# A change to a kernel

A Trainium2 kernel in Tile. Each change is traced through the code before it is run; then its result is given, and at the end why.

## The inputs

From the reference program:

~~~python
D_MODEL = 2048
BATCH = 1
SEQ = 256
DEPTH = 1
DEC_BATCH = 8
DEC_SEQ = 4
PAST_LEN = 2048
PAGE_SIZE = 128
EXPAND = 2
D_MIX = EXPAND * D_MODEL
D_RET = D_MIX // 2
D_RWKV = D_MIX - D_RET
RET_HEADS = 8
RET_HEAD_DIM = D_RET // RET_HEADS
RWKV_HEAD_DIM = 64
RWKV_HEADS = D_RWKV // RWKV_HEAD_DIM
DECAY_LORA = max(32, int(round(1.8 * math.sqrt(D_RWKV) / 32)) * 32)
A_LORA = DECAY_LORA
RET_CHUNK = 128
ROPE_THETA = 10000.0
NORM_EPS = 1e-6
GN_EPS = 1e-5
RWKV_GN_EPS = 64e-5
RET_Q = 0
RET_K = RET_Q + D_RET
RET_V = RET_K + D_RET
RET_G = RET_V + D_RET
RW_R = RET_G + D_RET
RW_K = RW_R + D_RWKV
RW_V = RW_K + D_RWKV
RW_G = RW_V + D_RWKV
RW_WD = RW_G + D_RWKV
RW_AD = RW_WD + DECAY_LORA
N_IN = RW_AD + A_LORA
N_SHIFT = 3 * D_RWKV + DECAY_LORA + A_LORA
kernel_name = 'hymba_retention_rwkv7_adaln_step'
_first_inputs = setup_inputs
_narrow_inputs = setup_inputs
~~~

The reference program's inputs, by name, type and shape:

~~~text
x_prompt: float32 [1, 256, 2048]
x_sample: float32 [8, 4, 2048]
c_prompt: float32 [1, 2048]
c_sample: float32 [8, 2048]
state_ret: float32 [1, 8, 8, 256, 256]
state_rwkv: float32 [1, 8, 32, 64, 64]
state_shift: float32 [1, 8, 2048]
norm_w: float32 [1, 2048]
w_ada: float32 [1, 2048, 6144]
b_ada: float32 [1, 6144]
w_in: float32 [1, 2048, 16576]
mu_shift: float32 [1, 6336]
w0_decay: float32 [1, 2048]
w2_decay: float32 [1, 96, 2048]
a0: float32 [1, 2048]
a2: float32 [1, 96, 2048]
k_k: float32 [1, 2048]
k_a: float32 [1, 2048]
r_k: float32 [1, 32, 64]
ln_x_w: float32 [1, 2048]
ln_x_b: float32 [1, 2048]
w_out: float32 [1, 4096, 2048]
final_norm_w: float32 [2048]
~~~

## The kernel

This version passes the check below. Parts that the changes do not touch are left out, as marked.

~~~python
import math
from contextlib import ExitStack
import numpy as np
import concourse.bass as bass
import concourse.tile as tile
from concourse import mybir
from concourse._compat import with_exitstack
F32 = mybir.dt.float32
F32R = mybir.dt.float32r
AF = mybir.ActivationFunctionType
ALU = mybir.AluOpType
AX = mybir.AxisListType
PSUM = bass.MemoryType.PSUM
P = 128
D = 2048
KT = D // P
TP = 256
NB = 8
TS = 4
NS = NB * TS
NR = TP + NS
C_PREV = 0
C_PR = NB
C_SM = NB + TP
NH = NB + NR
# ... lines 26 to 31 left out
CH = 32
HB = CH // 2
NC = TP // CH
LAMBDA = math.exp(-0.5)
def _consts():
# ... lines 37 to 45 left out
    pos = np.concatenate([np.arange(TP), np.tile(2048 + np.arange(TS), NB)]).astype(np.float32)
# ... lines 47 to 51 left out
    s, t = p[:, None] % CH, np.arange(CH)[None, :]
    same = (s // TS) == (t // TS)
    add("mwkv", np.concatenate([s < t, s <= t, (s < t) & same, (s <= t) & same], axis=1))
# ... lines 55 to 69 left out
    add("eps", np.concatenate([epsp, epss[:, None, :]], axis=1).transpose(0, 2, 1))
# ... lines 71 to 76 left out
    add("hl", np.stack(cols, axis=1))
    add("m16", (p[:, None] % 32) >= 16)
    add("amask", (p[:, None] % 64) < 32)
    add("bmask", (p[:, None] % CH) // TS == np.arange(NB)[None, :])
# ... lines 81 to 84 left out
    return np.concatenate([a for _, a in parts], axis=1), where
# ... lines 86 to 96 left out
):
# ... lines 98 to 100 left out
    MUL, ADD, SUB = ALU.mult, ALU.add, ALU.subtract
# ... lines 102 to 104 left out
    pacc = ctx.enter_context(tc.tile_pool(name="pacc", bufs=3, space=PSUM))
    ptp = ctx.enter_context(tc.tile_pool(name="ptp", bufs=3, space=PSUM))
    pch = ctx.enter_context(tc.tile_pool(name="pch", bufs=2, space=PSUM))
    yp = ctx.enter_context(tc.tile_pool(name="yp", bufs=1))
    mx = ctx.enter_context(tc.tile_pool(name="mx", bufs=1))
    rw_ctx = ctx.enter_context(ExitStack())
    rwp = rw_ctx.enter_context(tc.tile_pool(name="rw", bufs=1))
    hp_ctx = ctx.enter_context(ExitStack())
    hp_ = hp_ctx.enter_context(tc.tile_pool(name="hp", bufs=1, side="right"))
    def tps(name):
# ... lines 115 to 120 stand in the diff
        V.scalar_tensor_tensor(out=out, in0=in0, scalar=scalar, in1=in1, op0=op0, op1=op1)
    def ts(eng, out, in0, s1, s2, op0, op1=None):
        if op1 is None:
            eng.tensor_scalar(out=out, in0=in0, scalar1=s1, scalar2=None, op0=op0)
        else:
            eng.tensor_scalar(out=out, in0=in0, scalar1=s1, scalar2=s2, op0=op0, op1=op1)
    def act(out, in_, func, scale=1.0, bias=0.0):
        S.activation(out=out, in_=in_, func=func, bias=bias, scale=scale)
    c9 = lambda t: t.rearrange("p (c t) -> p c t", t=CH)
    bb = lambda t: t.rearrange("p (b t) -> p b t", t=TS)
    r128 = lambda ap: ap.rearrange("a (n f) -> (a n) f", f=P)
    quad = lambda h, i: slice(64 * h + 32 * i, 64 * h + 32 * i + 32)
    hs2 = [slice(0, 64), slice(64, 128)]
    ha2 = [slice(0, 32), slice(64, 96)]
    cst0 = cp.tile([P, CFIRST], F32, name="cst0")
    cst1 = cp.tile([P, CONSTS.shape[1] - CFIRST], F32, name="cst1")
    def K(name):
        o, n = CW[name]
        return cst0[:, o:o + n] if o < CFIRST else cst1[:, o - CFIRST:o - CFIRST + n]
    idn = K("ident")
# ... lines 141 to 146 left out
    modS = rwp.tile([P, 32, 9], F32, tag="on", name="modS")
# ... lines 148 to 152 left out
    HS = rwp.tile([P, KT, 9], F32, tag="itmp", name="HS")
# ... lines 154 to 164 left out
    def account(eng, cost):
        c = cur[0]
        t = max([clk[eng], clk["PE"]] + [v if e != eng else v - LAT + c.dep for e, v in c.done.items() if eng != "PE"])
        clk[eng] = t + cost
        if eng == "PE":
            recent.append((t, cost * weight[0]))
        c.done[eng] = t + cost + LAT
    def free(ap):
        n = 1
# ... lines 174 to 180 stand in the diff
        small[0] = n < 128
        weight[0] = 0.3 if m <= 64 and kk <= 64 and n <= 64 else 1.0
# ... lines 183 to 192 stand in the diff
            return (free(k["out"]) / 0.96 + 128) * 1e-3
        return (free(k["in_"] if name == "tensor_reduce" else a[1] if name == "bn_stats" else (k["out"] if "out" in k else a[0])) / 0.96 + 62) * 1e-3
    def c_act(name, a, k):
        return (free(k["out"] if "out" in k else a[0]) * 0.94 + 100) * 1e-3
    def c_pool(name, a, k):
        n = free(k["out"] if "out" in k else a[0])
        if k.get("op") == ALU.pow:
            pow_end[0] = max(clk["POOL"], cur[0].ready()) + n * 0.182
        return (n * (182 if k.get("op", k.get("op0")) == ALU.pow else 2.2) + 70) * 1e-3
# ... lines 202 to 210 left out
    V, S = Eng("DVE", nc.vector, c_dve), Eng("ACT", nc.scalar, c_act)
    G, T = Eng("POOL", nc.gpsimd, c_pool), Eng("PE", nc.tensor, c_pe)
# ... lines 213 to 215 left out
    SP = 99
    SPC = 1.2
# ... lines 218 to 224 left out
    def spawn(gen, delay=0):
        active.append([gen, Ctx(), clk["PE"] + 0.7 * delay, None, None])
# ... lines 227 to 234 left out
    PART, CHAIN = "part", "chain"
# ... lines 236 to 263 left out
    def flag(name):
        flags[name] = cur[0].ready()
    def wait(*names):
        while not all(n in flags for n in names):
            yield
        cur[0].done["flag"] = max(flags[n] for n in names)
        yield
    def pace(us=0.7):
        cur[0].done["DMA"] = clk["PE"] + us
        yield
# ... lines 274 to 289 left out
    ADA_TAGS = ("b4", "vkt", "s0b", "s0b", "AR", "BKt", "SC", "BK", "UV", "XR")
    class Block:
        def __init__(self, src, slots, after=None, before=None, is_split=True, width=512):
            self.src, self.slots, self.after = src, slots, ({} if after is None else after)
# ... lines 294 to 296 left out
        def load(self):
            if self.tag is None:
                self.raw = wp.tile([P, 512], F32, tag="raw", name="raw", bufs=RAW)
            else:
                self.raw = mx.tile([P, 1024], F32, tag=self.tag, name="raw", bufs=ADA_TAGS.count(self.tag))
            k = self.src.shape[0] // P
            load(out=self.raw[:, :self.width].rearrange("p (k c) -> p k c", k=k),
                 in_=self.src.rearrange("(k p) c -> p k c", p=P))
            self.there = dma(self.width * 1.43e-3)
        def prep(self, step, slack=False):
# ... lines 307 to 309 left out
            a = slice(0, self.width)
            old, cur[0] = cur[0], Ctx()
            if step == 0:
                self.hi = wp.tile([P, 512], F32R, tag="hi", name="whi", bufs=SPL)
                S.copy(self.hi[:, a], self.raw[:, a])
            else:
                self.lo = wp.tile([P, 512], F32R, tag="lo", name="wlo", bufs=SPL)
                pool = clk["DVE"] > clk["PE"] + VC and pool_free() < clk["PE"] + PB
                tt(G if pool else V, self.lo[:, a], self.raw[:, a], self.hi[:, a].bitcast(F32), SUB)
                self.free = cur[0].ready()
            cur[0] = old
    def wblocks(src, ncol, kgroups, widths, rhs, n, evacs, before=None, spare=None, kc=2, merge=True):
# ... lines 322 to 324 left out
        for ki, k0 in enumerate(kgroups):
            slots, after = [], {}
            blk = Block(src[k0 * P:(k0 + kc) * P], slots, after, before if ki == 0 else None, width=kc * ncol)
# ... lines 328 to 337 left out
            def slot(part, ki=ki):
                for b, k, j, k2, kind in part:
                    w, o = widths[j], sum(widths[:j])
                    first = k == kgroups[0] and kind == 0
                    if first:
                        pool, tag = {"ch": (pch, "ch"), "tp": (ptp, "tp")}.get(spare[j] if spare else "", (pacc, "acc"))
                        accs[j] = pool.tile([P, 512], F32, tag=tag, name="acc2" if spare else "acc")
                    a = slice(k2 * ncol + o, k2 * ncol + o + w)
                    rh, rl = rhs(k)
                    mm(accs[j][:w, :n], (b.lo if kind == 2 else b.hi)[:, a], rl if kind == 1 else rh,
# ... lines 348 to 403 left out
    def ada_blocks(n):
        out, box = [], {}
        per = 4 if n < 16 else 2
        nb = KT // per
        for kb in range(nb):
# ... lines 409 to 413 left out
            def slot(kb=kb, blk=blk):
                k0 = per * kb
                if k0 == 0 or per == 2 and kb % 2 == 0:
                    box["ps"] = tps("adaps")
                ps = box["ps"]
                for k in range(k0, k0 + per):
                    mm(ps[32 * (k % 4):32 * (k % 4) + 32, 0:256], cT[:, 9 * k:9 * k + 32],
# ... lines 421 to 438 left out
        def fin(t):
# ... lines 440 to 444 left out
            src = ps2[:, 0:32].rearrange("p (f i) -> p f i", f=2)[:, :, 0:9]
# ... lines 446 to 455 left out
    c9h = [mx.tile([9, 1024], F32, tag=t, name="c9") for t in ("AR", "BKt")]
# ... lines 457 to 466 left out
    xs, ssr = yf[0:NS, 2 * D:3 * D], yf[0:NB, 3 * D:4 * D]
# ... lines 468 to 486 left out
        th = mx.tile([9, 1024], F32, tag="SC", name="th")
# ... lines 488 to 502 left out
    for i, a in enumerate((xt[0], xt[1], xs)):
        n = a.shape[0]
        for hh, acc in enumerate((st, st2)):
            junk = mx.tile([P, 1024], F32, tag="BK" if hh else "UV", name="junk")
            S.activation(out=junk[:n], in_=a[:, hh * 1024:(hh + 1) * 1024], func=AF.Square, accum_out=acc[:n, i:i + 1])
    tt(G, st, st, st2, ADD)
    ts(G, st, st, 1.0 / D, 1e-6, MUL, ADD)
    tt(G, st, st, nhalf[:, 0:4], ALU.pow)
    for i, a in enumerate((xt[0], xt[1], xs)):
        ts(V, a, a, st[:a.shape[0], i:i + 1], None, MUL)
    ps = tps("pps2")
    T.transpose(ps[:, 0:96], pr2, idn[0:96, 0:96])
# ... lines 515 to 519 left out
    def hnorm(k):
        f = slice(k * P, (k + 1) * P)
        ps = tps("hps")
        T.transpose(ps[:, C_PR:C_PR + P], xt[0][:, f], idn)
        T.transpose(ps[:, C_PR + P:C_PR + 2 * P], xt[1][:, f], idn)
        T.transpose(ps[:, C_SM:C_SM + NS], xs[:, f], idn[0:NS, 0:NS])
        T.transpose(ps[:, 0:NB], ssr[:, f], idn[0:NB, 0:NB])
        hf = rwp.tile([P, NH], F32, tag="wc", name="hf", bufs=2)
        S.copy(hf[:, 0:NB], ps[:, 0:NB])
        ts(V, hf[:, C_PR:C_SM], ps[:, C_PR:C_SM], modS[:, 16 + k, 0:1], modS[:, k, 0:1], MUL, ADD)
        sv = bb(hf[:, C_SM:])
        tt(V, sv, bb(ps[:, C_SM:C_SM + NS]), modS[:, 16 + k, 1:9].unsqueeze(2).to_broadcast([P, NB, TS]), MUL)
        tt(V, sv, sv, modS[:, k, 1:9].unsqueeze(2).to_broadcast([P, NB, TS]), ADD)
        S.copy(Hhi[:, k, :], hf)
        tt(V, Hlo[:, k, :], hf, Hhi[:, k, :].bitcast(F32), SUB)
        G.tensor_copy(HS[:, k, 0:1], hf[:, C_SM - 1:C_SM])
        G.tensor_copy(HS[:, k, 1:9], sv[:, :, TS - 1])
    def h_gen(k):
        yield from wait(("ada", k // 2), ("ada", 8 + k // 2))
        hnorm(k)
        yield
        flag(("h", k))
    def mixed(acc, dst, w, mu, omu):
        act(dst[:w], acc[:w, C_PR:NH], AF.Identity, scale=omu)
# ... lines 544 to 546 left out
        stt(dv[:, :, 0], acc[:w, 0:NB], mu, dv[:, :, 0], MUL, ADD)
    def w_tile(name, tag="wc"):
        return rwp.tile([P, NH], F32, tag=tag, name=name, bufs=2)[:, 0:NR]
    def silu2(dst, ps):
        t = w_tile("sgt")
        act(t, ps, AF.Tanh, scale=0.5)
        act(dst, ps, AF.Copy, scale=0.5)
# ... lines 554 to 557 left out
    def in_group(c0, shift, evacs, before=None, ncol=256, widths=(P, P), spare=None, merge=True):
        return wblocks(w_in[0, :, c0:c0 + ncol], ncol, KG, widths, shift_rhs if shift else plain_rhs,
                       NH if shift else NR, evacs, before, spare, merge=merge)
    def lora_evac(j, acc):
# ... lines 562 to 565 left out
        else:
            flag("lora")
    eps_ = []
    for i in range(2):
        ep = rwp.tile([P, NC, 33], F32, name=f"ep{i}")
        es = rwp.tile([P, NB, 5], F32, name=f"es{i}")
# ... lines 572 to 574 left out
    keep = rwp.tile([P, NR], F32, name="keep")
    V.memset(keep, 1.0)
    V.memset(keep[:, 0:TP:CH], 0.0)
    V.memset(keep[:, TP:NR:TS], 0.0)
    def shift_gen():
        for g in range(4):
            ps = tps("shp")
            for i in range(4):
                T.transpose(ps[0:9, i * P:(i + 1) * P], HS[:, 4 * g + i, :], idn)
            so = mx.tile([9, 512], F32, tag="b4", name="sho")
            S.copy(so, ps[0:9, :])
# ... lines 586 to 589 left out
    def rwkv_blocks(q):
        f0 = 256 * q
        PT = [2 * q, 2 * q + 1]
        B = {"q": q}
# ... lines 594 to 599 left out
        def before():
            if q > 0:
                drain(("bk", q - 1))
            B["w2"] = w2 = rwp.tile([LORA, 2, 256], F32, tag="w2", name="w2")
# ... lines 604 to 606 left out
            B["em"] = rwp.tile([P, 2, NR], F32, tag="em", name="em")
            B["ta"] = rwp.tile([P, 2, NR], F32, tag="ta", name="ta")
            B["dec"] = [rwp.tile([P, 16], F32, tag=f"dec{p}", name="dec", bufs=2) for p in range(2)]
            spawn(lora_gen(), 4)
            spawn(main_gen())
        def load_state():
            spawn(state_gen())
        def state_gen():
            if q > 0:
                yield from wait(("out", q - 1, 0), ("out", q - 1, 1))
            B["s0r"] = []
            for p in range(2):
                s0r = rwp.tile([P, NB, 2, 32], F32, tag=f"s0r{p}", name="s0r")
                for h in range(2):
                    for kh in range(2):
                        for vh in range(2):
                            load(out=s0r[64 * h + 32 * kh:64 * h + 32 * kh + 32, :, vh, :],
# ... lines 624 to 626 left out
                            yield from pace()
                B["s0r"].append(s0r)
            cur[0].done["DMA"] = t
            yield
            flag(("s0r", q))
        def evac(what):
            def f(j, acc):
                if what == "g":
                    silu2(sg[:, j, :], acc[:, :NR])
                else:
                    i = "rkv".index(what)
                    if what != "r" and j == 0:
                        if q > 0:
                            drain(("bps", q - 1))
                        B[what + "w"] = rwp.tile([P, 2, NR], F32, tag=what + "w", name=what + "w")
# ... lines 642 to 644 left out
                if j == 1:
                    flag((what, q))
            return f
        def lora_gen():
# ... lines 649 to 651 left out
            yield from wait("lora")
            if q > 0:
                yield from wait(("bps", q - 1))
            t1s = []
            for p in range(2):
                zps = tps("zps")
                mm(zps[:, 0:NR], w2[:, 0, p * P:(p + 1) * P], twd)
                t1 = w_tile("t1", "wb")
                act(t1, zps[:, 0:NR], AF.Tanh, scale=0.5, bias=w0h(p))
                t1s.append(t1)
                yield
                aps = tps("aps")
                mm(aps[:, 0:NR], w2[:, 1, p * P:(p + 1) * P], tad)
                act(ta[:, p], aps[:, 0:NR], AF.Tanh, scale=0.5, bias=a0h(p))
                yield
            for p in range(2):
# ... lines 668 to 672 left out
                act(ep[:, :, 1:33], c9(la[:, 0:TP]), AF.Exp, scale=-0.5 * LAMBDA)
                act(es[:, :, 1:5], bb(la[:, TP:NR]), AF.Exp, scale=-0.5 * LAMBDA)
                act(em[:, p], la, AF.Exp, scale=0.5 * LAMBDA)
                yield
                V.tensor_copy(B["dec"][p][:, 0:8], ep[:, :, 32])
                V.tensor_copy(B["dec"][p][:, 8:16], es[:, :, 4])
            flag(("la", q))
        def main_gen():
            em, ta = B["em"], B["ta"]
            yield from wait(("k", q))
            kw = B["kw"]
            yield
            if q == 0:
                yield from shift_gen()
            sqs = []
            for p in range(2):
                sq = w_tile("sq", "wa")
                act(sq, kw[:, p], AF.Square, scale=kkc(p))
                sqs.append(sq)
            yield
            yield from head_sum(sqs, lambda p: sqs[p], True)
# ... lines 694 to 697 left out
            yield from wait(("la", q))
            if q > 0:
                yield from wait(("ops", q - 1))
            AR = mx.tile([P, 2, 9, 2, CH], F32, tag="AR", name="AR")
            for p in range(2):
                ep, es = eps_[p]
                stt(AR[:, p, 0:8, 0, :], c9(kkn[p][:, 0:TP]), -1.0, ep[:, :, 0:32], MUL, MUL)
                stt(bb(AR[:, p, 8, 0, :]), bb(kkn[p][:, TP:NR]), -1.0, es[:, :, 0:4], MUL, MUL)
                yield
            kps = []
            for p in range(2):
                kp = w_tile("kp", "wb")
                act(kp, ta[:, p], AF.Identity, scale=kah(p), bias=kaq(p))
# ... lines 711 to 714 left out
            yield from wait(("r", q))
            for p in range(2):
                ep, es = eps_[p]
                tt(V, AR[:, p, 0:8, 1, :], c9(r[:, p, 0:TP]), ep[:, :, 1:33], MUL)
                tt(V, bb(AR[:, p, 8, 1, :]), bb(r[:, p, TP:NR]), es[:, :, 1:5], MUL)
                yield
            BK = mx.tile([P, 2, 9, 2, CH], F32, tag="BK", name="BK")
            for p in range(2):
                stt(BK[:, p, :, 0, :], c9(ta[:, p]), 0.5, c9(em[:, p]), MUL, MUL)
                tt(V, BK[:, p, :, 1, :], c9(kps[p]), c9(em[:, p]), MUL)
                yield
                stt(kps[p], r[:, p], rkc(p), kps[p], MUL, MUL)
            flag(("bk", q))
            BKt = mx.tile([P, 2, 9, 64], F32, tag="BKt", name="BKt")
            SC = mx.tile([P, 2, 9, 64], F32, tag="SC", name="SC")
            UV = mx.tile([P, 2, 9, 64], F32, tag="UV", name="UV")
# ... lines 731 to 781 stand in the diff
            hsh = rwp.tile([P, 2, 9], F32, tag="hsh", name="hsh")
            for p in range(2):
                tq = rwp.tile([P, NR], F32, tag="tq", name="tq")
                V.transpose(tq, src[p])
                V.tensor_reduce(out=hsum[:, p], in_=c9(tq), axis=AX.X, op=ADD)
            for b in range(4):
                V.tensor_copy(hsh[32 * b:32 * b + 32], hsum[32 * (b ^ 1):32 * (b ^ 1) + 32])
            tt(V, hsum, hsum, hsh, ADD)
            if norm:
                ts(V, hsum, hsum, 1e-24, None, ALU.max)
                yield
                tt(G, hsum, hsum, nhalf[:, 0:18].rearrange("p (a c) -> p a c", a=2), ALU.pow)
            yield
            for p in range(2):
                V.transpose(dst(p), hsum[:, p].unsqueeze(2).to_broadcast([P, 9, CH]))
        def bonus_gen(kps):
            vw = B["vw"]
            yield from head_sum(kps, lambda p: yd(p))
            for p in range(2):
                tt(V, yd(p), yd(p), vw[:, p], MUL)
# ... lines 802 to 813 stand in the diff
                yield
            flag(("bkt", q))
        def inv_gen():
            SC = B["SC"]
            cur[0].urgent = False
            zt = B["zt"]
            z = zt[0:32, 0:1024].rearrange("s (t b) -> s t b", b=32)
            xt_ = zt[64:96, 0:1024].rearrange("s (t b) -> s t b", b=32)
            xr_ = zt[0:32, 0:512].rearrange("t (s b) -> t s b", b=32)
            xbf = zt[32:64, 0:1024]
            x3 = xbf.rearrange("b (t s) -> b t s", s=CH)
            diag = zt[32:64].rearrange("b (a r) -> b a r", a=2)[:, :, 0:512].rearrange(
                "b a (t s) -> b a t s", s=CH)[:, :, :, 0:HB]
            itmp = rwp.tile([P, 256], F32, tag="itmp", name="itmp")
            for h in range(2):
                for p in range(2):
                    o = (2 * h + p) * 8
                    S.copy(z[:, :, o:o + 8].rearrange("s t c -> s c t"), SC[64 * h:64 * h + 32, p, 0:8, 0:CH])
# ... lines 832 to 834 left out
            G.memset(x3[:, HB:, 0:HB], 0.0)
            yield
            cur[0].dep = SAME
            for j in range(1, HB - 1):
# ... lines 839 to 841 left out
                tt(V, tv, diag[:, :, j + 1:, j:j + 1].to_broadcast(shape), diag[:, :, j:j + 1, 0:j].to_broadcast(shape), MUL)
# ... lines 843 to 848 left out
            B["WT"] = WT = rwp.tile([P, 2, NC, CH], F32, tag="WT", name="WT")
            MR = rwp.tile([P, 2 * NC, HB], F32, tag="MR", name="MR")
            wv = WT.rearrange("s p c t -> s (p c) t")
            yield
            for h in range(2):
                S.copy(MR[ha2[h]], xr_[:, :, 16 * h:16 * h + 16].rearrange("t s b -> t b s"))
            for h in range(2):
                S.copy(wv[ha2[h]], xt_[:, :, 16 * h:16 * h + 16].rearrange("s t b -> s b t"))
            yield PART
            ps = tps("iva")
            for i in range(2 * NC):
                for a in ha2:
                    mm(ps[a, HB * i:HB * i + HB], SC[a, i // NC, i % NC, 0:CH], MR[a, i, :])
            S.copy(itmp[0:32], ps[0:32, 0:256])
            V.tensor_copy(itmp[64:96], ps[64:96, 0:256])
            yield PART
            ps = tps("ivb")
            for i in range(2 * NC):
                for a in ha2:
                    mm(ps[a.start:a.start + HB, HB * i:HB * i + HB], itmp[a, HB * i:HB * i + HB], wv[a, i, HB:])
            for a in ha2:
                a = slice(a.start, a.start + HB)
                V.tensor_copy(wv[a, :, HB:], ps[a, 0:256].rearrange("s (i t) -> s i t", t=HB))
            yield
            flag(("inv", q))
        def chain_gen():
            AR, BKt, UV, XR, WT, dec = B["AR"], B["BKt"], B["UV"], B["XR"], B["WT"], B["dec"]
            St, SP = [None, None], [None, None]
            cur[0].urgent = False
            chs = [pch.tile([P, 512], F32, tag="ch", name="ch") for p in range(2)]
            yield PART
# ... lines 880 to 898 stand in the diff
                        ts(V, sn, chs[p][:, 128:192], d, None, MUL)
                    else:
                        stt(sn, chs[p][:, 128:192], d, SP[p], MUL, ADD)
                    St[p] = sn
                    if c < NC - 1:
                        sp = rwp.tile([P, 64], F32, tag=f"SP{p}", name=f"SP{p}")
                        ts(V, sp, sn, dec[p][:, c + 1:c + 2], None, MUL)
                        SP[p] = sp
                yield CHAIN
            sos = []
            for p in range(2):
                so = rwp.tile([P, 64], F32, tag=f"SP{p}", name="so")
                V.transpose(so, St[p])
                sos.append(so)
            spawn(so_gen(sos), 3)
            cur[0].urgent = False
        def so_gen(sos):
            for p in range(2):
                for h in range(2):
                    for kh in range(2):
# ... lines 919 to 921 left out
                                  "p (vh k) -> p vh k", k=32))
                        yield from pace()
        def state_out(p, s0r):
            for h in range(2):
                for kh in range(2):
                    for vh in range(2):
                        store(out=rwkv_s[0, :, 2 * PT[p] + h, 32 * vh:32 * vh + 32,
                                         32 * kh:32 * kh + 32].rearrange("b v k -> v b k"),
                              in_=s0r[64 * h + 32 * kh:64 * h + 32 * kh + 32, :, vh, :])
# ... lines 931 to 989 stand in the diff
                    V.bn_stats(bst[:, 9 * p + c], XR[:, p, c, :])
                yield
            mean, dif, var = gst[:, 0], gst[:, 1], gst[:, 2]
            tt(V, mean, bst[:, :, 1], bst[:, :, 4], ADD)
            tt(V, dif, bst[:, :, 1], bst[:, :, 4], SUB)
            tt(V, var, bst[:, :, 2], bst[:, :, 5], ADD)
            tt(V, dif, dif, dif, MUL)
            stt(var, dif, 16.0, var, MUL, ADD)
            ts(V, mean, mean, 0.5, None, MUL)
            yield
            ts(G, var, var, 1.0 / 64, 64e-5, MUL, ADD)
            tt(G, var, var, nhalf[:, 0:18], ALU.pow)
            yield
            for p in range(2):
                tt(V, XR[:, p], XR[:, p], gst[:, 0, 9 * p:9 * p + 9].unsqueeze(2).to_broadcast([P, 9, 64]), SUB)
                yield
            for p in range(2):
                o = XR[:, p]
                tt(V, o, o, gst[:, 2, 9 * p:9 * p + 9].unsqueeze(2).to_broadcast([P, 9, 64]), MUL)
# ... lines 1009 to 1017 stand in the diff
                stt(on, on, lnw(p), yd(p), MUL, ADD)
                stt(yd(p), on, lnb(p), sg[:, p], ADD, MUL)
                yield
            flag(("rw", q))
        out = in_group(C_SHIFT[1] + f0, True, evac("k"), before, merge=q > 0)
        out += in_group(C_SHIFT[0] + f0, True, evac("r"), spare=("acc", "tp") if q == 0 else None, merge=q > 0)
        out += in_group(C_SHIFT[2] + f0, True, evac("v"))
        out += in_group(C_RWG + f0, False, evac("g"), load_state)
        return out
    def rtile(shape, tag, bufs=1, dt=F32):
        return mx.tile(shape, dt, tag=tag, name=tag, bufs=bufs)
    qpt = rtile([P, 2, NB, 32], "qp")
# ... lines 1030 to 1032 left out
    def ret_blocks(h):
        f0 = 256 * h
        B = {}
        halves = {}
        cs, sn = K("cos"), K("sin")
        def rot(i):
            def f(j, acc):
                if j == 0:
                    after_prev("ret")
                    B[i] = rtile([P, 2, NR], f"rot{i}")
                    S.copy(B[i][:, 1], acc[:, :NR])
                    tt(V, B[i][:, 0], B[i][:, 1], cs, MUL)
                    tt(V, B[i][:, 1], B[i][:, 1], sn, MUL)
                else:
# ... lines 1047 to 1049 left out
                    tt(G, B[i][:, 0], B[i][:, 0], t1, SUB)
                    tt(G, B[i][:, 1], B[i][:, 1], t3, ADD)
            return f
        def vev(j, acc):
# ... lines 1054 to 1056 left out
            S.copy(B["v"][:, j], acc[:, :NR])
            if j == 1:
                flag(("rv", h))
        def gev(j, acc):
# ... lines 1061 to 1064 left out
            if j == 1:
                flag(("rg", h))
        def before():
            spawn(mix())
# ... lines 1069 to 1071 left out
        def mix():
            dj, kdc, eps = K("dj"), K("kd"), K("eps")
            djs, kds, hl = K("djs"), K("kds"), K("hl")
            if h > 0:
                yield from wait(("ret", h - 1))
# ... lines 1077 to 1089 left out
            yield from wait(("rv", h))
            q, k, vT = B[0], B[1], B["v"]
            cur[0].urgent = False
            for b2 in range(2):
                for dt in range(2):
                    dst = qpt[:, dt].rearrange("p (g two) c -> p g two c", two=2)[:, :, b2, 4 * b2:4 * b2 + 4]
                    G.tensor_copy(dst, q[:, dt, TP:NR].rearrange("p (g two t) -> p g two t", two=2, t=4)[:, :, b2, :])
            def rep(t, dt):
                return t[:, dt, TP:NR].rearrange("p (b t) -> p b t", t=4).unsqueeze(2).to_broadcast([P, NB, 4, 4])
            kvr = rtile([P, 2, 2, P], "kv4")
            for dt in range(2):
                G.tensor_copy(kvr[:, 0, dt].rearrange("p (b c t) -> p b c t", c=4, t=4), rep(k, dt))
                G.tensor_copy(kvr[:, 1, dt].rearrange("p (b c t) -> p b c t", c=4, t=4), rep(vT, dt))
            yield
            ps = tps("rsc")
            for dt in range(2):
                mm(ps[:, 0:256], k[:, dt, 0:P], q[:, dt, 0:TP], start=(dt == 0), stop=(dt == 1))
            for dt in range(2):
                mm(ps[:, 256:384], k[:, dt, P:TP], q[:, dt, P:TP], start=(dt == 0), stop=(dt == 1))
            for dt in range(2):
                mm(ps[:, 384:416], kvr[:, 0, dt], q[:, dt, TP:NR], start=(dt == 0), stop=(dt == 1))
            sc, sd = rtile([P, 256], "khi"), rtile([P, P], "vhi")
            stt(sc[:, 0:P], ps[:, 0:P], dj[:, h:h + 1], K("caus"), MUL, MUL)
            act(sc[:, P:256], ps[:, P:256], AF.Copy, scale=dj[:, h:h + 1])
            stt(sd, ps[:, 256:384], dj[:, 8 + h:9 + h], K("caus"), MUL, MUL)
            stt(sct[:, :, 0:8], ps[:, 384:416].rearrange("p (g i) -> p g i", i=8), djs[:, h:h + 1],
                K("rets").rearrange("p (g i) -> p g i", i=8), MUL, MUL)
# ... lines 1117 to 1119 left out
            for i, t in enumerate((vT, k)):
                ps = tps("rtp")
                for jt in range(2):
                    for dt in range(2):
                        T.transpose(ps[:, 256 * jt + P * dt:256 * jt + P * dt + P], t[:, dt, jt * P:(jt + 1) * P], idn)
                if i == 0:
                    S.copy(vt.rearrange("p a b -> p (a b)"), ps)
                else:
                    for jt in range(2):
                        act(kt[:, jt], ps[:, 256 * jt:256 * jt + 256], AF.Copy,
                            scale=kdc[:, 8 * jt + h:8 * jt + h + 1])
                yield
            ps = tps("rrp")
            for i in range(2):
                for dt in range(2):
                    T.transpose(ps[:, 256 * i + P * dt:256 * i + P * dt + P], kvr[:, i, dt], idn)
            kf = rtile([P, 256], "kf")
            vf = rtile([P, 256], "vf")
            act(kf, ps[:, 0:256], AF.Copy, scale=kds[:, h:h + 1])
            S.copy(vf, ps[:, 256:512])
            yield
            on = [q[:, 0, 0:256], q[:, 1, 0:256], k[:, 0, 0:256]]
            stats, mv, rs = rtile([P, 3, 6], "stats"), rtile([P, 3, 2], "mv"), rtile([P, 3, 2], "rs")
            def norm1(*ii):
                for i in ii:
                    V.bn_stats(stats[:, i], on[i])
                    V.bn_aggr(mv[:, i], stats[:, i])
                yield
                a, n = slice(ii[0], ii[-1] + 1), len(ii)
                tt(G, rs[:, a, 0], mv[:, a, 1], eps[:, 3 * h + ii[0]:3 * h + ii[0] + n], ADD)
                tt(G, rs[:, a, 0], rs[:, a, 0], nhalf[:, 0:n], ALU.pow)
                for i in ii:
                    ts(G, rs[:, i, 1:2], mv[:, i, 0:1], rs[:, i, 0:1], -1.0, MUL, MUL)
            def norm2(i):
                act(on[i], on[i], AF.Identity, scale=rs[:, i, 0:1], bias=rs[:, i, 1:2])
            yield
            for i in range(2):
                ps = tps("rop")
                if i == 0:
                    mm(ps[:, 0:256], sc[:, 0:P], vt[:, 0])
                else:
                    mm(ps[:, 0:256], sc[:, P:256], vt[:, 0], start=True, stop=False)
                    mm(ps[:, 0:256], sd, vt[:, 1], start=False, stop=True)
                S.copy(on[i], ps[:, 0:256])
                yield
            yield from norm1(0, 1)
            so = rtile([P, 2, 256], "vT")
            for dt in range(2):
                ps = tps("rst")
                for jt in range(2):
                    mm(ps[:, 0:256], kt[:, jt, dt * P:(dt + 1) * P], vt[:, jt], start=(jt == 0), stop=(jt == 1))
                S.copy(so[:, dt], ps[:, 0:256])
# ... lines 1172 to 1179 left out
            S.copy(khi, kf)
            S.copy(vhi, vf)
            act(kf, kf, AF.Copy, scale=hl[:, 0:1])
            store(out=ret_p[0, 0, h].rearrange("(dt d) e -> d dt e", d=P), in_=so)
            flag(("reto", h))
            yield
            stt(k4, khi.bitcast(F32), hl[:, 1:2], kf, MUL, ADD)
            for b2 in range(2):
                t = kf if b2 == 0 else rtile([P, 256], "khi")
                act(t, vf, AF.Copy, scale=hl[:, 2 + 2 * b2:3 + 2 * b2])
# ... lines 1190 to 1192 left out
            gs = [slice(32 * g, 32 * g + 32) for g in range(4)]
            for r in range(2):
# ... lines 1195 to 1197 left out
                yield PART
                cps = tps("rcr")
                for dt in range(2):
                    for g in range(4):
                        mm(cps[gs[g], 0:256], qpt[:, dt, 2 * g + r], S0[2 * r + g // 2][:, g % 2, dt],
                           start=(dt == 0), stop=(r == 1 and dt == 1))
                if r == 0:
                    for g in range(4):
                        mm(cps[gs[g], 0:256], sct[:, g], vf, start=False, stop=True)
                    S.copy(on[2], cps[:, 0:256])
                else:
                    tt(V, on[2], cps[:, 0:256], on[2], ADD)
                for x in range(2):
                    s0 = S0[2 * r + x]
                    ups = [tps("ups") for gi in range(2)]
                    for dt in range(2):
                        for gi in range(2):
                            mm(ups[gi][:, 256 * dt:256 * dt + 256], k4[gs[2 * x + gi], dt * P:(dt + 1) * P],
                               v4[gs[2 * x + gi], r])
                    for gi in range(2):
                        stt(s0[:, gi], s0[:, gi], GAM[h] ** TS, ups[gi].rearrange("p (d e) -> p d e", d=2), MUL, ADD)
                    yield PART if x == 0 else None
                    for gi in range(2):
                        store(out=ret_s[0, 4 * x + 2 * gi + r, h].rearrange("(dt d) e -> d dt e", d=P), in_=s0[:, gi])
                    t = dma(1.46)
                    if r == 0:
                        spawn(next_s0(2 + x, t))
                    if r == 1 and x == 0:
                        yield from norm1(2)
            norm2(2)
            flag(("rcn", h))
            yield
            yield from wait(("rg", h), ("rw", h))
            sg = B["g"]
            for et in range(2):
                ps = tps("ryt")
                for i in range(3):
                    T.transpose(ps[:, i * P:(i + 1) * P], on[i][:, et * P:(et + 1) * P], idn)
# ... lines 1236 to 1241 left out
            flag(("ret", h))
        return (in_group(f0, False, rot(0), before) + in_group(2048 + f0, False, rot(1)) +
                in_group(4096 + f0, False, vev) + in_group(6144 + f0, False, gev))
    lora = in_group(C_LORA, True, lora_evac, ncol=2 * LORA, widths=(LORA, LORA), spare=("ch", "ch"), merge=False)
# ... lines 1246 to 1278 left out
    def first_split():
        yield from wait(("bkt", 7))
        pair = mx.tile([P, 2, 2, NR], F32R, tag="BK", name="ypair")
# ... lines 1282 to 1304 left out
    def split_gen():
        cur[0].urgent = True
        for i in range(1, 16):
            if i == 9:
                yield from wait(("rw", 7))
                rw_ctx.close()
                out_pool(9, 7)
            if korder[i] == 14:
                yield from wait(("ret", 7))
# ... lines 1314 to 1319 left out
    xv = [yf[:, 0:D], yf[:, D:2 * D], yf[0:NS, 2 * D:3 * D]]
# ... lines 1321 to 1333 left out
    def out_gen2(o, yt):
        f = slice(o * P, (o + 1) * P)
        yield from wait("xv")
# ... lines 1337 to 1352 left out
    def out_group(o0, n, kg, kc, before=None):
        return wblocks(w_out[0, :, o0 * P:(o0 + n) * P], n * P, kg, (P,) * n, y_rhs, NR, out_evac(o0), before, kc=kc)
    ob = out_group(0, 2, korder, 2, out_before)
    for b, k0 in zip(ob, korder):
        old = b.before
        b.before = (lambda old=old, k0=k0: (old() if old else None, drain(("ys", k0))))
# ... lines 1359 to 1361 left out
    per = 2
# ... lines 1363 to 1372 left out
    V.tensor_reduce(out=rr, in_=sst, op=ALU.add, axis=AX.X)
# ... lines 1374 to 1406 left out
~~~

## The check

Each version is built for the chip and then run in the instruction-level simulator with its race detector on. The run must end, and the outputs must be finite and agree with the reference within bounds. A version can fail by a data race, a semaphore race, a deadlock, NaN or inf, wrong values, a read of memory that it has not written, or a refusal by the build. The simulator fills memory that was never written with NaN and refuses most reads of bytes that still belong to an earlier tile. Tile gives a tile its slot at its first write; tiles of one tag take their slots in the order in which the code first writes them, while other ready work may be reordered; a deadlock over slots is found when the kernel is built. The race detector takes semaphore waits and drains, with what follows from them, as order. Queue order serves between TensorE's matmuls and transposes, except in the row-tile case below; on another engine it does not order a compute instruction's write after an earlier compute instruction's read, whatever the distance. It also counts as data races, when nothing orders them, two engines on one PSUM bank and 32-partition quadrant, reads included; two matmuls from different row tiles of one tiling mode into one bank and quadrant; and two Pool instructions in which different Q7 cores both read or both write the same 16 partitions, the cores being counted from each operand's start partition. A wait on an engine's compute instruction covers its earlier compute instructions. Most reads of SBUF or PSUM bytes last written under another tensor's name are refused, padding included.

## Change 1, to the kernel above

~~~diff
--- before.py
+++ after.py
@@ -115,6 +115,10 @@
         return ptp.tile([P, 512], F32, tag="tp", name=name)
     def mm(out, lhsT, rhs, start=True, stop=True):
         T.matmul(out, lhsT, rhs, start=start, stop=stop)
+    def mm4(out, lhsT, rhs):
+        four[0] = True
+        T.matmul(out, lhsT, rhs, start=True, stop=True)
+        four[0] = False
     def tt(eng, out, in0, in1, op):
         eng.tensor_tensor(out=out, in0=in0, in1=in1, op=op)
     def stt(out, in0, scalar, in1, op0, op1):
@@ -174,7 +178,7 @@
         for d in ap.shape[1:]:
             n *= d
         return n
-    small, weight = [False], [1.0]
+    small, weight, four = [False], [1.0], [False]
     def c_pe(name, a, k):
         n, m, kk = free(a[0]), a[0].shape[0], a[1].shape[0]
         switch = 0.08 if small[0] and n >= 256 else 0.0
@@ -183,10 +187,11 @@
         if m == 32 and n == 256 and kk == P:
             return 0.12 + switch
         passes, cyc = (1, 2) if name == "transpose" else (2, 2) if a[2].dtype == F32 else (1, 1)
+        par = 0.55 if four[0] else 1.0
         if m <= 64 and kk <= 64 and n == 512:
-            return passes * 0.215
+            return par * passes * 0.215
         if m <= 64 and kk <= 64 and n <= 64:
-            return passes * (n * cyc / 2.4e3 + m / 2.4e3) / 2 + (0.02 if kk == 32 else 0.005 if passes == 2 else 0)
+            return par * passes * (n * cyc / 2.4e3 + m / 2.4e3) / 2 + (0.02 if kk == 32 else 0.005 if passes == 2 else 0)
         return passes * (max(n * cyc / 2.4e3, m * 0.00084) + 0.0025) + switch
     def c_dve(name, a, k):
         if name == "scalar_tensor_tensor" and not isinstance(k["scalar"], float):
@@ -731,51 +736,58 @@
             B.update(AR=AR, BKt=BKt, SC=SC, UV=UV)
             mk = K("mwkv")
             flat = lambda t: t.rearrange("p a t -> p (a t)")
-            for p in range(2):
-                yield PART
-                for c0, c1, m0 in ((0, 8, 0), (8, 9, 64)):
-                    scp = tps("scp")
-                    for c in range(c0, c1):
-                        for h in hs2:
-                            mm(scp[h, 64 * (c - c0):64 * (c - c0) + 64], flat(BK[h, p, c]), flat(AR[h, p, c]))
-                    n = c1 - c0
-                    tt(V, SC[:, p, c0:c1, :], scp[:, 0:64 * n].rearrange("p (c t) -> p c t", t=64),
-                       mk[:, m0:m0 + 64].unsqueeze(1).to_broadcast([P, n, 64]), MUL)
-                yield from pace(SPC)
+            yield PART
+            scps, sc8 = [pch.tile([P, 512], F32, tag="ch", name="scp") for p in range(2)], [tps("scp") for p in range(2)]
+            for c in range(9):
+                for p in range(2):
+                    for h in range(2):
+                        o = hs2[h ^ p]
+                        t = scps[p][o, 64 * c:64 * c + 64] if c < 8 else sc8[p][o, 0:64]
+                        mm4(t, flat(BK[hs2[h], p, c]), flat(AR[hs2[h], p, c]))
+            for p in range(2):
+                tt(V, SC[:, p, 0:8, :], scps[p].rearrange("p (c t) -> p c t", t=64),
+                   mk[:, 0:64].unsqueeze(1).to_broadcast([P, 8, 64]), MUL)
+                tt(V, SC[:, p, 8, :], sc8[p][:, 0:64], mk[:, 64:128], MUL)
+            yield from pace(SPC)
             B["zt"] = mx.tile([P, 1056], F32, tag="b4", name="zt")
             spawn(inv_gen(), 1)
             spawn(turn_gen(BK, BKt))
             yield from wait(("v", q))
             spawn(bonus_gen(kps))
             vw = B["vw"]
-            for p in range(2):
-                V.transpose(UV[:, p, :, 32:64], c9(vw[:, p, :]))
-                yield
-                for h in range(2):
-                    S.copy(UV[quad(h, 1), p, :, 0:32], UV[quad(h, 0), p, :, 32:64])
+            yield from wait(("turn", q))
+            V.transpose(UV[:, 0, :, 32:64], c9(vw[:, 0, :]))
+            yield
+            for h in range(2):
+                S.copy(UV[quad(h, 1), 0, :, 0:32], UV[quad(h, 0), 0, :, 32:64])
+            yield
+            tq = rwp.tile([P, NR], F32, tag="tq", name="tq")
+            V.transpose(tq, vw[:, 1])
+            yield
+            for h in range(2):
+                for i in range(2):
+                    S.copy(UV[quad(1 - h, 1), 1, :, 32 * i:32 * i + 32], c9(tq)[quad(h, i)])
                 yield
             if q > 0:
                 yield from wait(("xr", q - 1))
             XR = mx.tile([P, 2, 9, 64], F32, tag="XR", name="XR")
             B["XR"] = XR
-            for p in range(2):
-                yield PART
-                for c0, c1 in ((0, 8), (8, 9)):
-                    avp = tps("avp")
-                    for c in range(c0, c1):
-                        for h in hs2:
-                            v = slice(h.start + 32, h.stop)
-                            mm(avp[h, 64 * (c - c0):64 * (c - c0) + 64], SC[v, p, c, :], UV[v, p, c, :])
-                    act(XR[:, p, c0:c1, :].rearrange("p c k -> p (c k)"), avp[:, 0:64 * (c1 - c0)], AF.Copy,
-                        scale=K("amask"))
-                yield from pace(SPC)
+            yield PART
+            avps, av8 = [pch.tile([P, 512], F32, tag="ch", name="avp") for p in range(2)], tps("avp")
+            for p in range(2):
+                for c in range(9):
+                    for h in hs2:
+                        v = slice(h.start + 32, h.stop)
+                        t = avps[p][h, 64 * c:64 * c + 64] if c < 8 else av8[h, 64 * p:64 * p + 64]
+                        mm(t, SC[v, p, c, :], UV[v, p, c, :])
+            for p in range(2):
+                act(XR[:, p, 0:8, :].rearrange("p c k -> p (c k)"), avps[p], AF.Copy, scale=K("amask"))
+            act(XR[:, :, 8, :], av8[:, 0:128].rearrange("p (a k) -> p a k", a=2), AF.Copy, scale=K("amask"))
+            yield from pace(SPC)
             yield from wait(("inv", q), ("bkt", q))
-            B["s0"] = mx.tile([P, 2, NB, 64], F32, tag="b4", name="s0")
-            B["xs"] = rwp.tile([P, 2, 64], F32, tag="MR", name="xs")
-            for p in range(2):
-                spawn(sample_gen(p), 2 + p)
+            spawn(sample_gen(), 2)
             yield from chain_gen()
-            yield from wait(("smp", q, 0), ("smp", q, 1), ("bps", q))
+            yield from wait(("smp", q), ("bps", q))
             yield from out_gen()
         def head_sum(src, dst, norm=False):
             hsum = rwp.tile([P, 2, 9], F32, tag="hsum", name="hsum")
@@ -802,12 +814,21 @@
                 yield
             flag(("bps", q))
         def turn_gen(BK, BKt):
+            T2 = B["UV"][:, 1]
             for a in range(2):
-                V.transpose(BKt[:, :, :, 32 * a:32 * a + 32], BK[:, :, :, a, :])
+                s = slice(32 * a, 32 * a + 32)
+                V.transpose(T2[:, :, s], BK[:, 1, :, a, :])
+                V.transpose(BKt[:, 0, :, s], BK[:, 0, :, a, :])
                 yield
             for h in range(2):
-                low, high = BKt[quad(h, 0), :, :, 32:64], BKt[quad(h, 1), :, :, 0:32]
-                sw = B["zt"][96:128, 0:576].rearrange("t (p c k) -> t p c k", p=2, c=9)
+                for i in range(2):
+                    for a in range(2):
+                        S.copy(BKt[quad(1 - h, a), 1, :, 32 * i:32 * i + 32], T2[quad(h, i), :, 32 * a:32 * a + 32])
+                    yield
+            flag(("turn", q))
+            for h in range(2):
+                low, high = BKt[quad(h, 0), 0, :, 32:64], BKt[quad(h, 1), 0, :, 0:32]
+                sw = c9(B["zt"][96:128, 0:288])
                 S.copy(sw, low)
                 S.copy(low, high)
                 S.copy(high, sw)
@@ -880,19 +901,22 @@
             for c in range(NC):
                 if c > 0:
                     for p in range(2):
-                        for h in hs2:
-                            mm(chs[p][h, 0:64], AR[h, p, c].rearrange("p a t -> p (a t)"), St[p][h, :])
+                        for h in range(2):
+                            mm4(chs[p][hs2[h ^ p], 0:64], AR[hs2[h], p, c].rearrange("p a t -> p (a t)"), St[p][hs2[h], :])
+                    for p in range(2):
                         tt(V, XR[:, p, c, :], chs[p][:, 0:64], XR[:, p, c, :], ADD)
                     yield CHAIN
                 for p in range(2):
                     for a in ha2:
-                        mm(chs[p][a, 64:128], WT[a, p, c, :], XR[a, p, c, :])
-                    S.copy(UV[0:32, p, c, :], chs[p][0:32, 64:128])
-                    V.tensor_copy(UV[64:96, p, c, :], chs[p][64:96, 64:128])
+                        mm4(chs[p][a.start + 32 * p:a.stop + 32 * p, 64:128], WT[a, p, c, :], XR[a, p, c, :])
+                for p in range(2):
+                    S.copy(UV[0:32, p, c, :], chs[p][32 * p:32 * p + 32, 64:128])
+                    V.tensor_copy(UV[64:96, p, c, :], chs[p][64 + 32 * p:96 + 32 * p, 64:128])
                 yield CHAIN
                 for p in range(2):
-                    for h in hs2:
-                        mm(chs[p][h, 128:192], BKt[h, p, c, :], UV[h, p, c, :])
+                    for h in range(2):
+                        mm4(chs[p][hs2[h ^ p], 128:192], BKt[hs2[h], p, c, :], UV[hs2[h], p, c, :])
+                for p in range(2):
                     sn = rwp.tile([P, 64], F32, tag=f"S{p}", name=f"S{p}", bufs=2)
                     d = dec[p][:, c:c + 1]
                     if c == 0:
@@ -931,59 +955,76 @@
                         dma(0.19)
                         yield from pace()
             flag(("out", q, p))
-        def sample_gen(p):
+        def sample_gen():
             AR, BKt, SC, UV, XR, dec = B["AR"], B["BKt"], B["SC"], B["UV"], B["XR"], B["dec"]
             yield from wait(("s0r", q), ("bkt", q))
             bm = K("bmask").unsqueeze(2).to_broadcast([P, NB, 64])
             fl = lambda t: t.rearrange("p b v -> p (b v)")
-            s0r = B["s0r"][p]
-            s0, xs_, uvm = B["s0"][:, p], B["xs"][:, p], s0r.rearrange("p b v k -> p b (v k)")
-            V.transpose(fl(s0), s0r.rearrange("p b v k -> p (b v k)"))
+            ob = lambda t: t.rearrange("p (b v) -> p b v", b=NB)
+            s0s = mx.tile([P, 2, NB, 64], F32, tag="b4", name="s0")
+            xs_ = rwp.tile([P, 2, 64], F32, tag="MR", name="xs")
+            uvm = [t.rearrange("p b v k -> p b (v k)") for t in B["s0r"]]
+            dcs = [dec[p][:, 8:16].unsqueeze(2).to_broadcast([P, NB, 64]) for p in range(2)]
+            for p in range(2):
+                V.transpose(fl(s0s[:, p]), fl(uvm[p]))
+                yield
             yield PART
-            xps = tps("xps")
-            for h in hs2:
-                mm(xps[h], AR[h, p, 8].rearrange("p a t -> p (a t)"), fl(s0)[h])
-            tt(V, uvm, xps.rearrange("p (b v) -> p b v", b=NB), bm, MUL)
-            V.tensor_reduce(out=xs_, in_=uvm.rearrange("p b v -> p v b"), axis=AX.X, op=ADD)
-            tt(V, XR[:, p, 8, :], XR[:, p, 8, :], xs_, ADD)
-            tt(V, s0, s0, dec[p][:, 8:16].unsqueeze(2).to_broadcast([P, NB, 64]), MUL)
+            xps = [tps("xps") for p in range(2)]
+            for p in range(2):
+                for h in range(2):
+                    mm4(xps[p][hs2[h ^ p]], AR[hs2[h], p, 8].rearrange("p a t -> p (a t)"), fl(s0s[:, p])[hs2[h]])
+            for p in range(2):
+                tt(V, uvm[p], ob(xps[p]), bm, MUL)
+            yield
+            for p in range(2):
+                V.tensor_reduce(out=xs_[:, p], in_=uvm[p].rearrange("p b v -> p v b"), axis=AX.X, op=ADD)
+                yield
+            tt(V, XR[:, :, 8, :], XR[:, :, 8, :], xs_, ADD)
             yield PART
             for it in range(3):
                 ups = tps("ups")
                 src = XR if it == 0 else UV
+                for p in range(2):
+                    for a in ha2:
+                        mm(ups[a, 64 * p:64 * p + 64], SC[a, p, 8, 0:CH], src[a, p, 8, :])
                 for a in ha2:
-                    mm(ups[a, 0:64], SC[a, p, 8, 0:CH], src[a, p, 8, :])
-                for a in ha2:
-                    tt(V, UV[a, p, 8, :], ups[a, 0:64], XR[a, p, 8, :], ADD)
+                    tt(V, UV[a, :, 8, :], ups[a, 0:128].rearrange("p (c v) -> p c v", c=2), XR[a, :, 8, :], ADD)
                 yield PART if it < 2 else None
-            tt(G, uvm, UV[:, p, 8, :].unsqueeze(1).to_broadcast([P, NB, 64]), bm, MUL)
+            for p in range(2):
+                tt(G, uvm[p], UV[:, p, 8, :].unsqueeze(1).to_broadcast([P, NB, 64]), bm, MUL)
+                tt(V, s0s[:, p], s0s[:, p], dcs[p], MUL)
+                yield
             yield PART
-            sps = tps("sps")
-            for h in hs2:
-                mm(sps[h], BKt[h, p, 8, :], fl(uvm)[h])
-            tt(V, uvm, sps.rearrange("p (b v) -> p b v", b=NB),
-               dec[p][:, 8:16].unsqueeze(2).to_broadcast([P, NB, 64]), MUL)
-            yield
-            tt(V, fl(s0), fl(s0), fl(uvm), ADD)
-            yield
-            V.transpose(s0r.rearrange("p b v k -> p (b v k)"), fl(s0))
-            yield
-            spawn(state_out(p, s0r))
-            flag(("smp", q, p))
+            sps = [tps("sps") for p in range(2)]
+            for p in range(2):
+                for h in range(2):
+                    mm4(sps[p][hs2[h ^ p]], BKt[hs2[h], p, 8, :], fl(uvm[p])[hs2[h]])
+            for p in range(2):
+                tt(V, uvm[p], ob(sps[p]), dcs[p], MUL)
+            yield
+            for p in range(2):
+                tt(V, s0s[:, p], s0s[:, p], uvm[p], ADD)
+                yield
+                V.transpose(fl(uvm[p]), fl(s0s[:, p]))
+                yield
+                spawn(state_out(p, B["s0r"][p]))
+            flag(("smp", q))
         def out_gen():
             SC, UV, XR = B["SC"], B["UV"], B["XR"]
             bst = rwp.tile([P, 18, 6], F32, tag="bst", name="bst")
             gst = rwp.tile([P, 3, 18], F32, tag="gst", name="gst")
-            for p in range(2):
-                yield PART
-                for c0, c1 in ((0, 8), (8, 9)):
-                    ops = tps("ops")
-                    for c in range(c0, c1):
-                        for h in hs2:
-                            mm(ops[h, 64 * (c - c0):64 * (c - c0) + 64], SC[h, p, c, :], UV[h, p, c, :])
-                    xv = XR[:, p, c0:c1, :].rearrange("p c k -> p (c k)")
-                    tt(V, xv, ops[:, 0:64 * (c1 - c0)], xv, ADD)
-                yield from pace(SPC)
+            yield PART
+            ops, op8 = [pch.tile([P, 512], F32, tag="ch", name="ops") for p in range(2)], tps("ops")
+            for p in range(2):
+                for c in range(9):
+                    for h in hs2:
+                        t = ops[p][h, 64 * c:64 * c + 64] if c < 8 else op8[h, 64 * p:64 * p + 64]
+                        mm(t, SC[h, p, c, :], UV[h, p, c, :])
+            for p in range(2):
+                xv = XR[:, p, 0:8, :].rearrange("p c k -> p (c k)")
+                tt(V, xv, ops[p], xv, ADD)
+            tt(V, XR[:, :, 8, :], op8[:, 0:128].rearrange("p (a k) -> p a k", a=2), XR[:, :, 8, :], ADD)
+            yield from pace(SPC)
             flag(("ops", q))
             for p in range(2):
                 for c in range(9):
@@ -1009,9 +1050,13 @@
                 on = rwp.tile([P, NR], F32, tag="on", name="on")
                 yield
                 for h in range(2):
-                    S.copy(o[quad(h, 0), :, 32:64], o[quad(h, 1), :, 0:32])
-                yield
-                V.transpose(c9(on), o[:, :, 32:64])
+                    S.copy(o[quad(h, 0), :, 32 - 32 * p:64 - 32 * p], o[quad(h ^ p, 1), :, 0:32])
+                yield
+                if p == 1:
+                    for h in range(2):
+                        S.copy(o[quad(h, 1), :, 0:32], o[quad(1 - h, 1), :, 32:64])
+                    yield
+                V.transpose(c9(on), o[:, :, 32 - 32 * p:64 - 32 * p])
                 yield
                 if p == 1:
                     flag(("xr", q))
~~~

### Trace

1. The hunks in order.
- `mm4` and `four`: the same matmul; `par` alters only the cost model.
- Scores: `scps` (two `pch` "ch" tiles) and `sc8` (two "tp" tiles); for p=1 the output half is `hs2[h ^ p]`.
- UV fill: waits on ("turn", q); p=1 goes through `tq` into `quad(1 - h, 1)`.
- `avps`, `av8`: both p at once; one merged `sample_gen`.
- `turn_gen`: `T2 = UV[:, 1]` as scratch; `BKt[:, 1]` with halves swapped.
- Chain: swapped outputs; the WT product for p=1 moves up 32 partitions.
- `sample_gen`: `xps`, `ups`, `sps` for both p; `s0s`, `xs_` allocated inside.
- `out_gen`: `ops`, `op8`; new un-swap copies.

2. Layout for p=1. Key-side tensors `AR`, `BK`, `St`, `s0s`, `dec` keep head h on `hs2[h]`. Token-side tensors put head h on `hs2[1-h]`. Scores contract `BK[hs2[h]]` with `AR[hs2[h]]` and land on `hs2[h ^ 1]`. `mwkv` depends on `p % CH`, `amask` on `p % 64`, `bmask` on `p % CH`, so a swap by 64 leaves them valid. `WT` derives from `SC` by partition half and is swapped with it.

3. UV for p=1. `c9(tq)[quad(h, i)]` holds (token, c, v=32i+j) of head h; it goes to `UV[quad(1-h, 1), 1, :, 32i:32i+32]`. All four blocks are written. Quadrants 0 and 2 still hold T2 data under the name UV until the chain (c<8) and the `ups` loop (c=8) overwrite them. `avp` reads only `v` = 32:64 and 96:128, and `it == 0` reads XR, so nothing reads the scratch as U.

4. BKt for p=1. `T2[quad(h, i), c, 32a+j]` is (token, a, k=32i+j); the target is `BKt[quad(1-h, a), 1, c, 32i+j]`. That matches the p=0 form (partition a·32+t, column k) on the other half; 8 copies cover 4 quadrants × 2 column blocks. These reads are traced before ("turn", q), the overwrites of step 3 after it, so Tile tracks the write-after-read on one tile.

5. Chain for p=1. `AR[hs2[h]]·St[hs2[h]]` lands on `hs2[h^1]`, where XR holds head h. `BKt[hs2[h]]·UV[hs2[h]]` is head 1-h and lands on `hs2[h^1]`, the key-side half of head 1-h, matching `dec`. The WT product writes 32:64 and 96:128, and the copies read `32*p:32*p+32` and `64+32*p:96+32*p`. The ScalarE and VectorE readers use different quadrants. `xps` and `sps` repeat the same two mappings.

6. Final un-swap, p=1. First `o[quad(0,0), 0:32]` ← `o[quad(1,1), 0:32]` (head 0, v 0:32) and `o[quad(1,0)]` ← `o[quad(0,1), 0:32]`. Then `o[quad(0,1), 0:32]` ← `o[quad(1,1), 32:64]` and the mirror. The second pair overwrites what the first read, on ScalarE; both are accesses of tile XR, tracked by Tile. The transpose of columns 0:32 gives head 0 on 0:64. For p=0 the slices equal the old ones. The values hold.

7. Do different row tiles write one bank and quadrant? The Trainium skill, "PSUM — Partial Sum Buffer", states that two TensorE writes from different row tiles of one tiling mode into one bank and quadrant collide. The Trainium skill, "TensorE: Matmul & The Clock Gate", takes the row from the operands' start partition and the column from the output's. Per tile:
- `scps[0]`, `sc8[0]`, `xps[0]`, `sps[0]`: row 0→0:64, row 64→64:128. Index 1: row 0→64:128, row 64→0:64. One row per quadrant in each tile.
- `avps[p]`, `av8`: row 32→0:64, row 96→64:128 for both p.
- `ups`: row 0→0:32, row 64→64:96 for both p. `ops`, `op8`: unswapped.
- `chs[1]`: steps one and three (64×64 mode) both send row 0→64:128, row 64→0:64. Step two (K=32, M=32) sends row 0→32:64 and row 64→96:128, so quadrants 1 and 3 see both rows.

8. Is that `chs[1]` overlap ordered? The modes differ (32×32 against 64×64), and data orders them too. Step two for `a`=0:32 reads `XR[0:32, 1, c]`, written by the add that read step one's output. Step three, h=0, writes 64:128 and reads `UV[0:64, 1, c]`, from `S.copy`, which waited on the first step-two matmul; its write to quadrant 3 also shares bank and quadrant with `V.tensor_copy(UV[64:96...], chs[1][96:128...])`, which Tile serialises and which follows the row-64 matmul. Step three, h=1, reads that copy's output. Step one at c+1 reads `sn`. At c=0 step one is absent; at c=7 nothing follows.

9. Does slot reuse cross rows? The "ch" tag has 2 slots and runs `scps`, `avps`, `chs`, `ops`, then the next q. Each tile's last matmul has an engine reader, and the next tile's first write waits for the release that depends on it. "tp" tiles behave alike. All changed matmuls are start=stop=True, so zero regions cost no sums.

10. Can "ch" deadlock? All four pairs are traced in sequence by `main_gen`, each fully read before the next. `scps` of q follows ("ops", q-1). `chs` readers need `WT`, `BKt`, `XR`, none of which needs a later "ch" tile. At q=0 the `lora` accumulators hold both slots; `scps` depends on them through ("la", 0), and their evacuation needs no `scps`.

11. Can "tp" (3 slots) deadlock? `sc8` takes two. The in-order PE writes `sc8` at c=8, after `scps`; its readers follow in the same step with no yield. `xps` and `sps` also write and read two tiles without a yield. At q=0 the `spare=("acc", "tp")` accumulator may hold one slot across steps: 1 + 2 = 3 fits. A further open tile from `ret` (`cps` plus two `ups` is 3) is traced with its readers before its yield. The PART/CHAIN scheduling lines 236 to 263 are left out.

12. Tags "b4", "MR", "tq". `s0s` is first written after ("inv", q) and ("bkt", q), when the printed readers of `zt` are traced; `xs_` follows the `iva` reads of `MR`. The new `tq` lives across a yield while `bonus_gen` may allocate "tq" (bufs=1). `bonus_gen` is spawned at ("v", q); `head_sum` does both of its `tq` tiles, transposes and reduces, in its first step without a yield. Step order: if `head_sum` of q ran between `V.transpose(tq, vw[:, 1])` and the copies, its `tq` would wait on ScalarE copies that depend only on that transpose, so no cycle forms unless an earlier ScalarE instruction waits on it. `main_gen` passes at least three yields before the new `tq`, so bonus comes first.

13. Operands. Two-SBUF-input VectorE ops (`XR`/`xs_`, `s0s`/`dcs`, `s0s`/`uvm`) start at partition 0; `UV[a]` adds take one PSUM input. Cross-quadrant moves are single-input 32-partition copies. `tt(G, uvm[p], ...)` has SBUF operands all from partition 0. `V.transpose(T2[:, :, s], BK[:, 1, :, a, :])` is [128, 9, 32] on both sides. No SBUF tag grows.

14. Weighing. Index maps agree, every new read has a writer under its own name, and no bank and quadrant takes two rows of one tiling mode unordered. The riskiest access is step two of the chain into quadrants 1 and 3 of `chs[1]`, closed by the XR add and the two UV copies. A slot deadlock through the unseen scheduler remains the residual risk. The version should pass.

Verdict before the run: it passes the check (chance of passing: 77 in 100).

### Result

The version passed the check. It also gave the right result on a Trainium2 chip.

## Why change 1 passed

A near version failed with a data race:

~~~text
PsumBankConflict: PSUM bank conflict (core 0): PE WRITE(scp_1946) and the earlier PE WRITE(scp_1946) both use PSUM bank 3, partitions 64-95, and nothing orders them: the earlier instruction is PE instruction #942 and engine PE is only synchronized with PE instructions through #872. PSUM collision: two Tensor Engine matmuls from different row tiles (stationary operands at SBUF partitions 64 and 0, tiling mode 64x64) write the same PSUM bank quadrant (partitions 64-127 and 64-127) without ordering. The PE array runs different row tiles of one tiling mode concurrently; on trn2 this is NRT error 1004 (PSUM_COLLISION) at 4 or more fp32 columns per matmul and silently wrong sums at 1-2 columns.
[cut]
~~~

From that version to this one:

~~~diff
--- before.py
+++ after.py
@@ -738,16 +738,15 @@
             flat = lambda t: t.rearrange("p a t -> p (a t)")
             yield PART
-            scps, sc8 = [pch.tile([P, 512], F32, tag="ch", name="scp") for p in range(2)], tps("scp")
+            scps, sc8 = [pch.tile([P, 512], F32, tag="ch", name="scp") for p in range(2)], [tps("scp") for p in range(2)]
             for c in range(9):
                 for p in range(2):
                     for h in range(2):
                         o = hs2[h ^ p]
-                        t = scps[p][o, 64 * c:64 * c + 64] if c < 8 else sc8[o, 64 * p:64 * p + 64]
+                        t = scps[p][o, 64 * c:64 * c + 64] if c < 8 else sc8[p][o, 0:64]
                         mm4(t, flat(BK[hs2[h], p, c]), flat(AR[hs2[h], p, c]))
             for p in range(2):
                 tt(V, SC[:, p, 0:8, :], scps[p].rearrange("p (c t) -> p c t", t=64),
                    mk[:, 0:64].unsqueeze(1).to_broadcast([P, 8, 64]), MUL)
-            tt(V, SC[:, :, 8, :], sc8[:, 0:128].rearrange("p (a t) -> p a t", t=64),
-               mk[:, 64:128].unsqueeze(1).to_broadcast([P, 2, 64]), MUL)
+                tt(V, SC[:, p, 8, :], sc8[p][:, 0:64], mk[:, 64:128], MUL)
             yield from pace(SPC)
             B["zt"] = mx.tile([P, 1056], F32, tag="b4", name="zt")
~~~

The change sends the score matmul for `p` = 1 to the other half: `o = hs2[h ^ p]`, while the operands stay at `hs2[h]`. At c = 8 the four matmuls run (p, h) = (0,0), (0,1), (1,0), (1,1), with rows 0, 64, 0, 64 and outputs 0:64, 64:128, 64:128, 0:64.

The rule stands in the message and in the Trainium skill, "PSUM — Partial Sum Buffer": matmuls from different row tiles of one tiling mode must not write one bank and quadrant unordered; disjoint columns do not help.

The near version wrote all four into one tile, `sc8[o, 64 * p:64 * p + 64]`. Partitions 64-127 then took row 64 from (0,1) and row 0 from (1,0), back to back, with queue order only. The message fits: `scp_1946` twice, rows 64 and 0, mode 64x64, bank 3. By that page the chip is harmed too (near version on a chip: not run).

The passing line `[tps("scp") for p in range(2)]` gives each p its own bank, and `sc8[p][o, 0:64]` leaves one row per quadrant. `av8`, `op8` and `ups` stay shared between both p, since their outputs are not swapped by p. `chs[1]` does see both rows in quadrants 1 and 3, in different modes and ordered through the `XR` add and the `UV` copies.

The trace in hindsight. Step 7 decided it: the per-tile row list shows `sc8[0]` and `sc8[1]` each with one row per quadrant, exactly what the near version lacked. One clause is false: step 12 says the ScalarE copies out of `tq` depend only on the transpose, but they overwrite `UV[quad(1 - h, 1), 1]`, part of `T2`, so they also follow the reads in `turn_gen` that step 4 names; those reads are traced earlier and do not touch `tq`, so no cycle results. Step 14 ranked `chs[1]` as the riskiest access, whereas the near run points at the c = 8 score tiles. Step 11 rested on the left-out PART/CHAIN scheduling, step 10 on the partly left-out `lora_evac`, and the closing order in step 12 ("bonus comes first") on the unseen scheduler. The successful build settles the slot-deadlock doubt for "tp", "ch" and "tq"; the right values settle the index maps of steps 2 to 6.

To carry over. When a change moves a tiled matmul's output partitions away from its operands' start partition, list for every PSUM tile which rows write each quadrant, small leftover tiles shared across loop indices included. Two rows of one tiling mode must not write one bank and quadrant unless a wait or an explicit drain orders them; separate tiles, or a data dependency between them through another engine, serve.
